# A change to a kernel

A Trainium2 kernel in raw Bass. Each change is traced through the code before it is run; then its result is given, and at the end why.

## The inputs

From the reference program:

~~~python
D_MODEL = 1024
BATCH = 1
SEQ = 128
DEPTH = 2
DEC_BATCH = 1
DEC_SEQ = 256
PAST_LEN = 128
GRID_W = 64
HEAD_DIM = 64
ATTN_SCALE = HEAD_DIM ** -0.5
H_A = 4
W_A = H_A * HEAD_DIM
RET_CHUNK = 64
GN_EPS = 1e-5
H_B = 6
KV_B = 2
W_B = H_B * HEAD_DIM
KV_W_B = KV_B * HEAD_DIM
WINDOW = 128
BAND_BLOCK = 128
ROPE_BASE = 10000.0
H_C = 6
W_C = H_C * HEAD_DIM
NA_ROWS = 8
NA_COLS = 16
NA_QBLK = 16
NA_KCOLS = 32
MIX_WIDTH = W_A + W_B + W_C
SPLIT_POINTS = (W_A, 2 * W_A, 3 * W_A, 4 * W_A, 4 * W_A + W_B, 4 * W_A + W_B + KV_W_B,
                4 * W_A + W_B + 2 * KV_W_B, 4 * W_A + W_B + 2 * KV_W_B + W_C,
                4 * W_A + W_B + 2 * KV_W_B + 2 * W_C)
IN_WIDTH = 4 * W_A + W_B + 2 * KV_W_B + 3 * W_C
N_EXPERTS = 64
TOP_K = 6
N_GROUPS = 8
TOPK_GROUPS = 4
D_EXPERT = 256
D_SHARED = 256
ROUTE_SCALE = 2.5
MOE_BLOCK = 128
ALPHA = (2 * DEPTH) ** 0.25
BETA = (8 * DEPTH) ** -0.25
LN_EPS = 1e-5
NEG_INF = -1e30
~~~

The reference program's inputs, by name, type and shape:

~~~text
x_prompt: float32 [1, 128, 1024]
x_sample: float32 [1, 256, 1024]
state_ret_fwd: float32 [1, 2, 4, 64, 64]
state_ret_bwd: float32 [1, 2, 4, 64, 64]
cache_win_k: float32 [1, 2, 2, 128, 64]
cache_win_v: float32 [1, 2, 2, 128, 64]
cache_na_k: float32 [1, 2, 6, 128, 64]
cache_na_v: float32 [1, 2, 6, 128, 64]
c: float32 [1, 1024]
c_ctx: float32 [1024]
w_in: float32 [2, 1024, 2816]
w_out: float32 [2, 1024, 1024]
ret_decay_fwd: float32 [2, 4]
ret_decay_bwd: float32 [2, 4]
ret_gn_g: float32 [2, 256]
ret_gn_b: float32 [2, 256]
win_sink: float32 [2, 6]
na_rpb: float32 [2, 6, 15, 31]
w_mod: float32 [2, 1024, 6144]
b_mod: float32 [2, 6144]
ln1_g: float32 [2, 1024]
ln1_b: float32 [2, 1024]
ln2_g: float32 [2, 1024]
ln2_b: float32 [2, 1024]
w_router: float32 [2, 1024, 64]
b_router: float32 [2, 64]
w_expert_gu: float32 [2, 64, 1024, 512]
w_expert_down: float32 [2, 64, 256, 1024]
w_shared_gu: float32 [2, 1024, 512]
w_shared_down: float32 [2, 256, 1024]
~~~

## The kernel

This version passes the check below. Parts that the changes do not touch are left out, as marked.

~~~python
import numpy as np
import concourse.bass as bass
from concourse import mybir
from contextlib import ExitStack
F32 = mybir.dt.float32
F32R = mybir.dt.float32r
I32 = mybir.dt.int32
ALU = mybir.AluOpType
ACT = mybir.ActivationFunctionType
AX = mybir.AxisListType
P = 128
DM = 1024
KD = DM // P
DEPTH = 2
TILES = 3
TOK = TILES * P
HD = 64
CH = 512
W_IN = 2816
QA, KA, VA, GA, QB, KB, VB, QC, KC, VC = 0, 256, 512, 768, 1024, 1408, 1536, 1664, 2048, 2432
H_A, H_B, H_C = 4, 6, 6
SCALE = HD ** -0.5
ALPHA = float((2 * DEPTH) ** 0.25)
EPS = 1e-5
# ... lines 25 to 27 left out
E = 64
# ... lines 29 to 32 left out
NG = 4
ND = 2
UN = 4
MODC = 6 * DM // CH
# ... lines 37 to 44 stand in the diff
    p = np.arange(P)[:, None]
# ... lines 46 to 60 left out
    c0 = np.clip(qc - 8, 0, 48)
# ... lines 62 to 80 left out
    put("empty", np.tile([1.0 * FAR, 1.0 * FAR, 0.0], E)[None, :])
# ... lines 82 to 88 stand in the diff
    names += [("qkT", b) for b in range(15)] + [("kctxT", 0), ("kctxT", 1)]
    for h in range(H_A):
# ... lines 91 to 104 left out
    names += [("sgu", t) for t in range(TILES)]
    for t in range(TILES):
        names += [("shT", t), ("sy", t, 0), ("sy", t, 1)]
# ... lines 108 to 115 stand in the diff
    soft = [(m, t, h) for t in range(TILES) for m in "BC" for h in (0, 3)]
    with ExitStack() as ctx:
        begins = {}
        def sb(name, cols, dt=F32, rows=P):
# ... lines 120 to 122 left out
        def rounded(name, base, cols, at=0):
# ... lines 124 to 127 left out
        ring = [sb(f"ring{i}", KD * CH) for i in range(NG)]
# ... lines 129 to 131 left out
        rows = sb("rows", DM)
        condT = sb("condT", KD * 2)[:].rearrange("p (k c) -> p k c", c=2)
# ... lines 134 to 136 left out
        psum = [ctx.enter_context(nc.psum_tensor(f"bank{i}", [P, 512], F32)) for i in range(8)]
# ... lines 138 to 140 left out
        class Carve:
            def __init__(self, base, at=0):
                self.base, self.at = base, at
            def __call__(self, n):
                self.at += n
                assert self.at <= self.base.shape[1], self.at
# ... lines 147 to 154 stand in the diff
        qkT = c(15 * TOK).rearrange("p (b t) -> p b t", b=15)
        c = Carve(A, TILES * DM)
        xg = [c(DM), c(DM)]
# ... lines 158 to 162 left out
        table = c(TILES * E * 3).rearrange("p (t e v) -> p t e v", t=TILES, e=E)
# ... lines 164 to 177 left out
        gn = c(2 * 256)
# ... lines 179 to 188 left out
        down = [c(2 * DM).rearrange("p (k n) -> p k n", k=2) for _ in range(ND)]
        gateb = c(2 * DM).rearrange("p (c d) -> p c d", c=2)
        lnb = c(2 * DM).rearrange("p (r d) -> p r d", r=2)
# ... lines 192 to 216 left out
        slot_idx = sb("slot_idx", 2 * (E + 2), I32)[:].rearrange("p (v e) -> p v e", v=2)
        slot_w = sb("slot_w", E)
        now_idx = [sb(f"now_idx{i}", 1, I32) for i in range(4)]
        c = Carve(cmisc)
# ... lines 221 to 228 stand in the diff
                ("cst_loaded", "tokens_loaded", "cond_loaded", "cond_turned", "cond_done", "far_set"))
            blk0 = c0.enter_context(nc.Block())
            @blk0.sync
            def _(sp):
# ... lines 233 to 235 left out
                sp.dma_start(cond[0:KD, :], a["c_ctx"].rearrange("(k p) -> k p", p=P)).then_inc(cond_loaded, 16)
                sp.dma_start(cond[KD:2 * KD, :], a["c"][0].rearrange("(k p) -> k p", p=P)).then_inc(cond_loaded, 16)
# ... lines 238 to 254 left out
        with ExitStack() as lctx:
            l = lctx.enter_context(nc.Fori(0, DEPTH))
            def at_layer(name):
                return a[name][bass.ds(l, 1)]
# ... lines 259 to 261 left out
            def sem(name):
                layer_sems.append(lctx.enter_context(nc.semaphore(name)))
                return layer_sems[-1]
            full = [sem(f"bank_full{i}") for i in range(8)]
            free = [sem(f"bank_free{i}") for i in range(8)]
            ring_ready = [sem(f"ring_ready{i}") for i in range(NG)]
# ... lines 268 to 274 stand in the diff
            bias_loaded, bias_masked = sem("bias_loaded"), sem("bias_masked")
            small_ready, gn_ready = sem("small_ready"), sem("gn_ready")
            dneg_ready, softplus_ready, lg_ready = sem("dneg_ready"), sem("softplus_ready"), sem("lg_ready")
            act_step = sem("act_step")
            decay_raw, decay_cut, decay_ready = sem("decay_raw"), sem("decay_cut"), sem("decay_ready")
            pa_ready, zeta_ready, kz_ready = sem("pa_ready"), sem("zeta_ready"), sem("kz_ready")
            qx_raw, qx_ready, state_ready = sem("qx_raw"), sem("qx_ready"), sem("state_ready")
            var_ready, root_ready, gate_ready, ya_written = sem("var_ready"), sem("root_ready"), sem("gate_ready"), sem("ya_written")
            neg_ready, sinkx_ready, exp_done = sem("neg_ready"), sem("sinkx_ready"), sem("exp_done")
            probT_ready, y_written, yT_ready = sem("probT_ready"), sem("y_written"), sem("yT_ready")
            b_ready, x_ready, lvar_ready, lroot_ready = sem("b_ready"), sem("x_ready"), sem("lvar_ready"), sem("lroot_ready")
            wr_loaded, xm_saved, score_ready, mask_ready = sem("wr_loaded"), sem("xm_saved"), sem("score_ready"), sem("mask_ready")
            most_ready, xg_zeroed = sem("most_ready"), sem("xg_zeroed")
            table_empty, entries_ready, entries_sent, table_loaded = (
# ... lines 289 to 295 stand in the diff
                        ("slots_ready", "gathered0", "gathered1", "xT_full", "xT_ready",
# ... lines 297 to 299 left out
            MAIN, OVER = pass_sems("main"), pass_sems("over")
# ... lines 301 to 306 left out
            def done(eng, name):
                b, n = groups[name]
                eng.wait_ge(full[b], n + 1)
                return psum[b]
            def give(ins, name):
                ins.then_inc(free[groups[name][0]], 1)
# ... lines 313 to 315 left out
            soft_of = {g: s for g, s in enumerate(soft)}
            last_c1 = max(g for g, s in enumerate(soft) if s[:2] == ("C", 1))
            ring_base = [(CHUNKS - i + NG - 1) // NG for i in range(NG)]
# ... lines 319 to 328 stand in the diff
                        done(sp, last_use[n - NG])
# ... lines 330 to 341 stand in the diff
                        for name, w in (("ret_gn_g", 256), ("ret_gn_b", 256), ("b_router", E), ("win_sink", H_B),
# ... lines 343 to 349 stand in the diff
                        kv = kctx.rearrange("p (h d) -> p h d", d=HD)
# ... lines 351 to 361 left out
                def load_bias(t):
                    rp = at_layer("na_rpb")
                    for rr in range(2):
                        r = 2 * t + 1 - rr
# ... lines 366 to 386 stand in the diff
                sp.wait_ge(yT_ready, 8)
                sp.wait_ge(caches_stored, 64)
                sp.wait_ge(states_stored, 32)
                sp.dma_start(down[0], at_layer("w_shared_down").rearrange("a (k p) n -> p (a k) n", p=P)).then_inc(down_ready[0], 16)
                sp.dma_start(wr, at_layer("w_router").rearrange("a (k p) e -> p (a k) e", p=P)).then_inc(wr_loaded, 16)
# ... lines 392 to 423 left out
                sp.dma_start(scratch_x.rearrange("(t p) d -> p t d", p=P), xm).then_inc(xm_saved, 16)
                expert_loads(MAIN, 0)
                sp.wait_ge(most_ready, 1)
                with sp.If(sp.value_load(most[0:1, 0:1], min_val=0, max_val=TOK) > P):
                    sp.wait_ge(MAIN["pass_done"], 1)
                    expert_loads(OVER, 0)
                    sp.wait_ge(OVER["pass_done"], 1)
                    expert_loads(OVER, 1)
# ... lines 432 to 445 stand in the diff
                ident, flip, ones, before = const("ident"), const("flip"), const("ones"), const("before")
                def begin(name):
                    assert next(turn) == name, name
                    b, n = groups[name]
                    if n > 0:
                        pe.wait_ge(free[b], n)
                    return psum[b]
                def end(ins, name):
                    ins.then_inc(full[groups[name][0]], 1)
# ... lines 455 to 463 stand in the diff
                    for c_ in range(2):
                        for f in range(2):
                            spread(("m", which, c_, f, 0), sc + c_, CH * f, CH)
# ... lines 467 to 472 left out
                def turn_x(which):
                    for t in range(TILES):
                        for g in range(2):
                            name = ("xT", which, t, g)
                            bank = begin(name)
# ... lines 478 to 499 stand in the diff
                        ins = pe.matmul(bank[:, 0:cols], xmT[:, k, P * t:P * t + P], w[:, k, 0:cols],
                                        start=(k == 0), stop=(k == KD - 1))
# ... lines 502 to 505 left out
                for b, col in enumerate(qk_cols):
                    bank = begin(("qkT", b))
                    for t in range(TILES):
                        src = ksw[:, t, :] if col is None else h[:, t, col:col + P]
# ... lines 510 to 527 left out
                for hh in range(H_A):
# ... lines 529 to 534 left out
                    for t in (1, 2):
# ... lines 536 to 538 left out
                        for r in range(2):
# ... lines 540 to 545 stand in the diff
                    for hh in range(H_A):
# ... lines 547 to 578 left out
                def mix(g):
# ... lines 580 to 582 left out
                    for i in range(3):
                        bank = begin(("pT", g, i))
# ... lines 585 to 590 stand in the diff
                        pe.wait_ge(probT_ready, 3 * g + i + 1)
# ... lines 592 to 599 left out
                    end(ins, ("pv", g))
# ... lines 601 to 608 stand in the diff
                for b, col in enumerate(y_cols):
                    bank = begin(("yT", b))
# ... lines 611 to 616 stand in the diff
                    for t in range(TILES):
                        w = chunk(MODC + INC + n)
# ... lines 619 to 711 left out
                with pe.If(pe.value_load(most[0:1, 0:1], min_val=0, max_val=TOK) > P):
# ... lines 713 to 718 stand in the diff
                def link(ins):
# ... lines 720 to 736 stand in the diff
                dec = small[:, DEC:DEC + 8]
                link(dve.tensor_scalar(dneg, dec, -1.0, None, ALU.mult))
# ... lines 739 to 741 left out
# ... lines 742 to 747 stand in the diff
                            tiles = (0,) if c_ == 0 else (1, 2)
# ... lines 749 to 753 left out
                            dve.wait_ge(free[groups[("m", which, c_, f, 0)][0]], groups[("m", which, c_, f, 0)][1] + 1)
# ... lines 755 to 761 left out
                for i, (n, t) in enumerate(HG):
                    if i % 2 == 0:
                        cols = min(CH, W_IN - CH * n)
# ... lines 765 to 770 left out
                r1, r2, r3, r4 = (rt[:, 256 * i:256 * i + 256].rearrange("p (h d) -> p h d", h=8) for i in range(4))
# ... lines 772 to 853 left out
                def weigh(g):
# ... lines 855 to 865 left out
                    dve.sem_inc(free[groups[("pv", g)][0]], 1)
                    dve.sem_inc(y_written, 1)
                for g in range(len(soft) + 1):
                    if g < len(soft):
# ... lines 870 to 901 stand in the diff
                dve.wait_ge(score_ready, 1)
                link(dve.tensor_tensor(sel[:, :, 0:E], score, small[:, 0:E].unsqueeze(1).to_broadcast([P, TILES, E]), ALU.add))
# ... lines 904 to 950 left out
                dve.sem_inc(free[groups[("pos",)][0]], 1)
                dve.tensor_copy(most[:, 0:1], wsum[:, 4:5]).then_inc(most_ready, 1)
                def shared_tail(t):
                    bank = done(dve, ("shT", t))
                    link(dve.tensor_copy(shT, bank[:, 0:2 * P].rearrange("p (k t) -> p k t", k=2)))
                    dve.sem_inc(free[groups[("shT", t)][0]], 1)
                    dve.sem_inc(shT_ready, 1)
                    dve.wait_ge(xm_saved, 16)
# ... lines 959 to 964 stand in the diff
                    if t >= 2:
                        done(dve, ("shT", t - 2))
                    link(dve.tensor_tensor(hid_s[t % 2], sg_s[t], bank[:, F:2 * F], ALU.mult))
                    dve.sem_inc(free[groups[("sgu", t)][0]], 1)
# ... lines 969 to 974 stand in the diff
                    if p:
                        dve.wait_ge(MAIN["pass_done"], 1)
                    if q:
                        dve.wait_ge(S["pass_done"], q)
                    else:
                        dve.sem_inc(S["hid_ready"], 2)
# ... lines 981 to 989 stand in the diff
# ... lines 990 to 993 left out
                        dve.tensor_copy(ys[s][:, CH:DM], psum[6][:, :]).then_inc(S["ys_ready"], 1)
                    def low_weights(it, i, j):
                        dve.wait_ge(S["wh_ready"], it * (2 * UN) + (2 * (b + i) + j + 1))
                        half = slice(4 * j, 4 * j + 4)
                        dve.tensor_tensor(w_lo[i % UN][:, half, :], ring_view(i % UN)[:, half, :], w_hi[j].bitcast(F32), ALU.subtract).then_inc(S["wl_ready"], 1)
# ... lines 999 to 1031 left out
                with dve.If(dve.value_load(most[0:1, 0:1], min_val=0, max_val=TOK) > P):
# ... lines 1033 to 1057 stand in the diff
                act.activation(lg, lg, ACT.Ln, bias=1.0).then_inc(softplus_ready, 1)
                bank = done(act, ("gn",))
                give(act.activation(gn, bank[:, :], ACT.Copy), ("gn",))
                act.wait_ge(free[groups[("gn",)][0]], groups[("gn",)][1] + 1)
                act.sem_inc(gn_ready, 1)
# ... lines 1063 to 1072 left out
                for i, (n, t) in enumerate(HG):
                    if i % 2 == 1:
                        cols = min(CH, W_IN - CH * n)
# ... lines 1076 to 1084 left out
                for r, ramp in enumerate(("from_start", "from_end")):
                    for hh in range(H_A):
                        p0 = 64 * (hh % 2)
                        act.activation(qx[p0:p0 + 64, r, hh // 2, :], const(ramp)[p0:p0 + 64, :], ACT.Exp,
                                       scale=lg[p0:p0 + 64, 4 * r + hh:4 * r + hh + 1]).then_inc(act_step, 1)
                act.wait_ge(act_step, 11)
                act.sem_inc(qx_raw, 1)
                for hh in range(H_A):
                    if hh:
                        act.wait_ge(decay_ready, hh)
                    act.activation(decay_f, const("absdiff"), ACT.Exp, scale=lg[:, hh:hh + 1]).then_inc(decay_raw, 1)
                    act.activation(decay_b, const("absdiff"), ACT.Exp, scale=lg[:, 4 + hh:5 + hh]).then_inc(decay_raw, 1)
                    if hh == 0:
                        for g, n in ((0, 4), (1, 1)):
                            bank = done(act, ("kctxT", g))
                            give(act.activation(kctxT[:, 4 * g:4 * g + n, :], bank[:, 0:P * n].rearrange("p (b k) -> p b k", b=n),
                                                ACT.Copy), ("kctxT", g))
                            act.wait_ge(free[groups[("kctxT", g)][0]], groups[("kctxT", g)][1] + 1)
# ... lines 1103 to 1110 stand in the diff
                        nk = P if t == 0 else 3 * P
                        for i in range(3):
                            bank = done(act, ("pT", g - 1, i))
                            give(act.activation(probT[:, i, 0:nk], bank[:, 0:nk], ACT.Copy), ("pT", g - 1, i))
                            act.wait_ge(free[groups[("pT", g - 1, i)][0]], groups[("pT", g - 1, i)][1] + 1)
                            act.sem_inc(probT_ready, 1)
                    if g < len(soft):
# ... lines 1118 to 1120 left out
                        for i in range(3):
                            c_ = 3 * g + i
# ... lines 1123 to 1125 left out
                        if m == "B":
                            act.wait_ge(sinkx_ready, sum(s[0] == "B" for s in soft[:g + 1]))
                            act.activation(sinke[:, 3 * g:3 * g + 3], sinkx[:, 3 * g:3 * g + 3], ACT.Exp).then_inc(act_step, 1)
                            act.wait_ge(act_step, 11 + sum(s[0] == "B" for s in soft[:g + 1]))
                        for i in range(3):
# ... lines 1131 to 1136 stand in the diff
                    act.wait_ge(free[groups[("yT", b)][0]], groups[("yT", b)][1] + 1)
# ... lines 1138 to 1144 stand in the diff
                        for f in range(2):
                            bank = done(act, ("b", which, r, f))
                            dst = (gateb[:, r, :] if r < 2 else lnb[:, r - 2, :])[:, CH * f:CH * f + CH]
# ... lines 1148 to 1157 stand in the diff
                act.activation(score, bank[:, 0:TILES * E].rearrange("p (t e) -> p t e", t=TILES), ACT.Sigmoid).then_inc(score_ready, 1)
                act.wait_ge(score_ready, 1)
                act.sem_inc(free[groups[("logit",)][0]], 1)
# ... lines 1161 to 1203 left out
                with act.If(act.value_load(most[0:1, 0:1], min_val=0, max_val=TOK) > P):
# ... lines 1205 to 1213 stand in the diff
                    pool.wait_ge(bias_loaded, 32 * H_C * (t + 1))
                    nm = const("na_mask").unsqueeze(1).to_broadcast([P, H_C, 256])
                    pool.tensor_tensor(nab, nab, nm, ALU.add).then_inc(bias_masked, 1)
                mask_bias(0)
                for hh in range(H_A):
                    pool.wait_ge(decay_raw, 2 * hh + 2)
                    pool.affine_select(out=decay_f, in_=decay_f, compare_op=ALU.is_ge, fill=0.0, base=-P,
                                       pattern=[[1, TOK]], channel_multiplier=-1)
# ... lines 1222 to 1227 stand in the diff
                    pool.indirect_dma_start(slots, bass.IndirectOffsetOnAxis(ap=place_i[:, j:j + 1], axis=0),
# ... lines 1229 to 1231 left out
                pool.dma_start(table.rearrange("p t e v -> p t (e v)"), slots.rearrange("(t p e) v -> p t (e v)", p=P, e=E)).then_inc(table_loaded, 16)
# ... lines 1233 to 1238 left out
                def expert_pass(S, q):
# ... lines 1240 to 1278 left out
                    pool.sem_inc(S["pass_done"], 1)
                expert_pass(MAIN, 0)
                pool.wait_ge(most_ready, 1)
                with pool.If(pool.value_load(most[0:1, 0:1], min_val=0, max_val=TOK) > P):
                    expert_pass(OVER, 0)
# ... lines 1284 to 1289 stand in the diff
            nc.gpsimd.dma_reset(range(numbers[0], numbers[-1] + 1))
# ... lines 1291 to 1324 left out
~~~

## The check

Each version is built for the chip and then run in the instruction-level simulator with its race detector on. The run must end, and the outputs must be finite and agree with the reference within bounds. A version can fail by a data race, a semaphore race, a deadlock, NaN or inf, wrong values, a read of memory that it has not written, or a refusal by the build. The simulator fills memory that was never written with NaN and refuses most reads of bytes that still belong to an earlier tile.

## Change 1, to the kernel above

~~~diff
--- before.py
+++ after.py
@@ -37,8 +37,9 @@
 INC = (W_IN + CH - 1) // CH
 OUTC = DM // CH
 CHUNKS = MODC + INC + OUTC + 1
-NROW = 17
-LN_ROW, SMALL_ROW = 12, 16
+EARLY = 4
+LATE = MODC - EARLY
+LN_ROW, SMALL_ROW, BIAS_ROW, LATE_ROW, OUT_ROW = 4, 8, 32, 64, 96
 SINK, DEC = 64, 70
 CONSTS = {}
 def constants():
@@ -82,7 +83,7 @@
     return np.ascontiguousarray(np.concatenate(parts, 1))
 NCONST = constants().shape[1] - 3 * E
 def psum_groups():
-    names = [("mod", n) for n in range(MODC)] + [("small",), ("gn",)]
+    names = [("mod", n) for n in range(EARLY)] + [("small",), ("gn",)]
     names += [("m", 0, c, f, w) for c in range(2) for f in range(2) for w in range(2)]
     names += [("xT", 0, t, g) for t in range(TILES) for g in range(2)]
     names += [("h", n, t) for n in range(INC) for t in range(TILES)]
@@ -108,8 +109,11 @@
     uses = [0] * 8
     out = {}
     for n, name in enumerate(names):
-        out[name] = (n % 8, uses[n % 8])
-        uses[n % 8] += 1
+        out[name] = (n % 7, uses[n % 7])
+        uses[n % 7] += 1
+    for n in range(EARLY, MODC):
+        out[("mod", n)] = (7, uses[7])
+        uses[7] += 1
     return out, names, uses
 def build(nc, a, o):
     groups, order, bank_uses = psum_groups()
@@ -147,8 +151,7 @@
                 return self.base[:, self.at - n:self.at]
         c = Carve(A)
         xm = c(TILES * DM).rearrange("p (t d) -> p t d", t=TILES)
-        raw, bmod, stage0, stage1 = c(DM), c(DM), c(CH), c(CH)
-        stage = [stage0, stage1]
+        stage = [rows[OUT_ROW:OUT_ROW + 2, CH * i:CH * i + CH] for i in range(2)]
         cond = c(P)
         c = Carve(A)
         h = c(TILES * W_IN).rearrange("p (t d) -> p t d", t=TILES)
@@ -221,8 +224,11 @@
         lg, dneg, small, zeta = c(8), c(8), c(80), c(8)
         mx, neg, den, sinkx, sinke, recip = c(36), c(36), c(36), c(36), c(36), c(36)
         mean, var = c(12), c(12)
-        bn, bnag, rstd = c(12), c(2), c(1)
-        mod_row = {"sh1": 0, "sc1": 2, "g1": 4, "sh2": 6, "sc2": 8, "g2": 10}
+        bn, bnag, rstd, shift = c(12), c(2 * TILES), c(TILES), c(TILES)
+        mod_row = {"sh1": 0, "sc1": 2, "g1": LATE_ROW, "sh2": LATE_ROW + 2, "sc2": LATE_ROW + 4, "g2": LATE_ROW + 6}
+        def mod_dst(n):
+            r = 2 * (n // 2) if n < EARLY else LATE_ROW + 2 * (n // 2) - EARLY
+            return rows[r:r + 2, CH * (n % 2):CH * (n % 2) + CH]
         with ExitStack() as c0:
             cst_loaded, tokens_loaded, cond_loaded, cond_turned, cond_done, far_set = (
                 c0.enter_context(nc.semaphore(n)) for n in
@@ -268,7 +274,7 @@
             down_ready = [sem(f"down_ready{i}") for i in range(ND)]
             dve_step = sem("dve_step")
             stage_ready, stage_sent = sem("stage_ready"), [sem("stage_sent0"), sem("stage_sent1")]
-            rows_loaded, bmod_loaded, rows_ready = sem("rows_loaded"), sem("bmod_loaded"), sem("rows_ready")
+            rows_loaded, bmod_loaded = sem("rows_loaded"), sem("bmod_loaded")
             xm_ready, xmT_ready = sem("xm_ready"), sem("xmT_ready")
             h_dve, h_act, rope_done, qkT_ready = sem("h_dve"), sem("h_act"), sem("rope_done"), sem("qkT_ready")
             ctx_loaded, kctxT_ready = sem("ctx_loaded"), sem("kctxT_ready")
@@ -289,7 +295,9 @@
                 sem("table_empty"), sem("entries_ready"), sem("entries_sent"), sem("table_loaded"))
             ssilu_done, shid_ready, shT_ready = sem("ssilu_done"), sem("shid_ready"), sem("shT_ready")
             caches_stored, states_stored, experts_done = sem("caches_stored"), sem("states_stored"), sem("experts_done")
-            back = [sem("rows_back0"), sem("rows_back1")]
+            back = [sem(f"rows_back{t}") for t in range(TILES)]
+            x_pool, rows_summed, shift_ready, normal_ready, scaled_ready = (
+                sem("x_pool"), sem("rows_summed"), sem("shift_ready"), sem("normal_ready"), sem("scaled_ready"))
             idx_seen = sem("idx_seen")
             def pass_sems(tag):
                 return {n: sem(f"{n}_{tag}") for n in
@@ -319,10 +327,15 @@
             down_base = [1, 0]
             def ring_view(i):
                 return ring[i][:].rearrange("p (k n) -> p k n", k=KD)
+            rr = [ring[i][:].rearrange("p (k d) -> p k d", d=DM) for i in range(NG)]
+            back_in = [[(rr[0], 0, 4), (rr[1][:, 0:2, :], 4, 2)],
+                       [(rr[2], 0, 4), (rr[3][:, 0:2, :], 4, 2)],
+                       [(rr[1][:, 2:4, :], 0, 2), (rr[3][:, 2:4, :], 2, 2), (down[0], 4, 2)]]
+            back_rows = [[dst[:, j, :] for dst, k0, n in back_in[t] for j in range(n)] for t in range(TILES)]
             @blk.sync
             def _(sp):
-                last_use = ([("mod", i) for i in range(MODC)] + [("h", i, 2) for i in range(INC)] +
-                            [("y", i, 2) for i in range(OUTC)] + [("sgu", 2)])
+                last_use = ([("mod", i) for i in range(EARLY)] + [("h", i, 2) for i in range(INC)] +
+                            [("mod", i) for i in range(EARLY, MODC)] + [("y", i, 2) for i in range(OUTC)] + [("sgu", 2)])
                 def load_chunk(n, src, w=CH):
                     s = n % NG
                     if n >= NG:
@@ -330,12 +343,11 @@
                     sp.dma_start(ring_view(s)[:, :, 0:w], src).then_inc(ring_ready[s], 16)
                 def chunks(name):
                     return at_layer(name).rearrange("a (k p) n -> p (a k) n", p=P)
-                for i in range(MODC):
+                for i in range(EARLY):
                     load_chunk(i, chunks("w_mod")[:, :, CH * i:CH * i + CH])
                     if i == 1:
-                        bm = at_layer("b_mod").rearrange("a (r d) -> (a r) d", r=6)
-                        for c_ in range(2):
-                            sp.dma_start(bmod[c_:12:2, :], bm).then_inc(bmod_loaded, 16)
+                        sp.dma_start(rows[BIAS_ROW:BIAS_ROW + 6, :], at_layer("b_mod").rearrange("a (r d) -> (a r) d", r=6)
+                                     ).then_inc(bmod_loaded, 16)
                         for r, name in enumerate(("ln1_g", "ln1_b", "ln2_g", "ln2_b")):
                             sp.dma_start(rows[LN_ROW + r:LN_ROW + r + 1, :], at_layer(name)).then_inc(rows_loaded, 16)
                         at = 0
@@ -343,7 +355,7 @@
                                         ("ret_decay_fwd", H_A), ("ret_decay_bwd", H_A)):
                             sp.dma_start(rows[SMALL_ROW:SMALL_ROW + 1, at:at + w], at_layer(name)).then_inc(rows_loaded, 16)
                             at += w
-                    if i == 5:
+                    if i == 3:
                         at, n = CONSTS["empty"]
                         for t in range(TILES):
                             sp.dma_start(slots.rearrange("(t p e) v -> t p (e v)", p=P, e=E)[t], a["consts"][:, at:at + n]).then_inc(table_empty, 16)
@@ -366,21 +378,31 @@
                         for hh in range(H_C):
                             src = bass.AP(rp.tensor, rp.offset + (hh * 15 * 31 + (7 - r) * 31 + 15 - 63), [[1, 64], [31, 4], [1, 64]])
                             sp.dma_start(nab[64 * rr:64 * rr + 64, hh, :].rearrange("p (r c) -> p r c", r=4), src).then_inc(bias_loaded, 16)
-                load_bias(0)
+                def load_late(i):
+                    n = EARLY + i
+                    load_chunk(EARLY + INC + i, chunks("w_mod")[:, :, CH * n:CH * n + CH])
                 for i in range(INC):
                     w = min(CH, W_IN - CH * i)
-                    load_chunk(MODC + i, chunks("w_in")[:, :, CH * i:CH * i + w], w)
-                for i in range(OUTC):
-                    load_chunk(MODC + INC + i, chunks("w_out")[:, :, CH * i:CH * i + CH])
+                    load_chunk(EARLY + i, chunks("w_in")[:, :, CH * i:CH * i + w], w)
+                    if i == 3:
+                        load_bias(0)
+                for i in range(4):
+                    load_late(i)
                 sp.wait_ge(h_dve, h_on_dve)
                 sp.wait_ge(h_act, h_on_act)
                 for name, col, nh in (("new_win_k", KB, 2), ("new_win_v", VB, 2), ("new_na_k", KC, 6), ("new_na_v", VC, 6)):
                     sp.dma_start(of_layer(o, name).rearrange("h p d -> p h d"),
                                  h[:, 0, col:col + nh * HD].rearrange("p (h d) -> p h d", d=HD)).then_inc(caches_stored, 16)
+                load_late(4)
+                load_late(5)
                 sp.wait_ge(state_ready, 1)
                 for r, name in enumerate(("new_fwd", "new_bwd")):
                     sp.dma_start(of_layer(o, name).rearrange("h d e -> d h e"),
                                  stout[0:64, 256 * r:256 * r + 256].rearrange("p (h e) -> p h e", h=H_A)).then_inc(states_stored, 16)
+                load_late(6)
+                load_late(7)
+                for i in range(OUTC):
+                    load_chunk(MODC + INC + i, chunks("w_out")[:, :, CH * i:CH * i + CH])
                 done(sp, ("s", last_c1, 2))
                 load_bias(1)
                 load_chunk(CHUNKS - 1, chunks("w_shared_gu"))
@@ -432,14 +454,11 @@
                     sp.nop()
                 sp.wait_ge(experts_done, 1)
                 for t in range(TILES):
-                    if t == 2:
-                        sp.wait_ge(x_ready, 4)
                     src = scratch_y.rearrange("(t p k) d -> t p k d", p=P, k=TOPK)[t]
-                    s = 2 * (t % 2)
-                    sp.dma_start(ring[s][:].rearrange("p (k d) -> p k d", d=DM), src[:, 0:4, :]).then_inc(back[t % 2], 16)
-                    sp.dma_start(ring[s + 1][:].rearrange("p (k d) -> p k d", d=DM)[:, 0:2, :], src[:, 4:6, :]).then_inc(back[t % 2], 16)
-                for s in range(2):
-                    sp.wait_ge(back[s], 64 - 32 * s)
+                    for dst, k0, n in back_in[t]:
+                        sp.dma_start(dst, src[:, k0:k0 + n, :]).then_inc(back[t], 16)
+                for t in range(TILES):
+                    sp.wait_ge(back[t], 16 * len(back_in[t]))
             @blk.tensor
             def _(pe):
                 turn = iter(order)
@@ -455,9 +474,10 @@
                 def chunk(n):
                     pe.wait_ge(ring_ready[n % NG], 16 * (n // NG + 1))
                     return ring_view(n % NG)
-                def spread(name, row, c0, n, k=16):
+                def spread(name, row, c0, n, k=8):
                     bank = begin(name)
-                    end(pe.matmul(bank[:, 0:n], ident[0:k, row:row + 1].to_broadcast([k, P]), rows[0:k, c0:c0 + n],
+                    lo = LATE_ROW if row >= LATE_ROW else 0
+                    end(pe.matmul(bank[:, 0:n], ident[lo:lo + k, row:row + 1].to_broadcast([k, P]), rows[lo:lo + k, c0:c0 + n],
                                   start=True, stop=True), name)
                 def spread_mod(which):
                     sc, sh = (mod_row["sc1"], mod_row["sh1"]) if which == 0 else (mod_row["sc2"], mod_row["sh2"])
@@ -478,22 +498,39 @@
                             for k in range(4):
                                 ins = pe.transpose(bank[:, P * k:P * k + P], xm[:, t, P * (4 * g + k):P * (4 * g + k + 1)], ident)
                             end(ins, name)
-                for n in range(MODC):
-                    w = chunk(n)
+                def modulation(n, c_, k0, bank):
+                    w = ring_view(c_ % NG)
+                    for k in (k0, k0 + 1):
+                        pe.matmul(bank[0:2, :], condT[:, k, :], w[:, k, :], start=(k == 0), stop=False)
+                    if k0 + 2 == KD:
+                        r = BIAS_ROW + n // 2
+                        end(pe.matmul(bank[0:2, :], ident[BIAS_ROW:BIAS_ROW + 6, r:r + 1].to_broadcast([6, 2]),
+                                      rows[BIAS_ROW:BIAS_ROW + 6, CH * (n % 2):CH * (n % 2) + CH], start=False, stop=True), ("mod", n))
+                def late_step(i):
+                    n, k0 = EARLY + i // 4, 2 * (i % 4)
+                    if k0 == 0:
+                        chunk(EARLY + INC + i // 4)
+                        if i:
+                            pe.wait_ge(free[7], i // 4)
+                    modulation(n, EARLY + INC + i // 4, k0, psum[7])
+                for n in range(EARLY):
+                    chunk(n)
                     bank = begin(("mod", n))
-                    for k in range(KD):
-                        ins = pe.matmul(bank[0:2, :], condT[:, k, :], w[:, k, :], start=(k == 0), stop=(k == KD - 1))
-                    end(ins, ("mod", n))
-                pe.wait_ge(rows_ready, 1)
+                    if n == 0:
+                        pe.wait_ge(bmod_loaded, 16)
+                    for k0 in range(0, KD, 2):
+                        modulation(n, n, k0, bank)
+                for s in range(2):
+                    pe.wait_ge(stage_sent[s], 16 * (EARLY // 2))
                 pe.wait_ge(rows_loaded, 160)
-                spread(("small",), SMALL_ROW, 512, E + 14, 17)
-                spread(("gn",), SMALL_ROW, 0, 512, 17)
+                spread(("small",), SMALL_ROW, 512, E + 14, 9)
+                spread(("gn",), SMALL_ROW, 0, 512, 9)
                 spread_mod(0)
                 pe.wait_ge(xm_ready, 1)
                 turn_x(0)
                 pe.wait_ge(xmT_ready, 6)
                 for n, t in HG:
-                    w = chunk(MODC + n)
+                    w = chunk(EARLY + n)
                     cols = min(CH, W_IN - CH * n)
                     bank = begin(("h", n, t))
                     for k in range(KD):
@@ -540,6 +577,8 @@
                             ins = pe.matmul(out, qx[p0:p0 + 64, r, g, P * (t - 1):P * t], s0[p0:p0 + 64, r, g, :],
                                             start=False, stop=(r == 1))
                     end(ins, ("oA", hh))
+                    late_step(2 * hh)
+                    late_step(2 * hh + 1)
                 bank = begin(("state",))
                 pe.wait_ge(kz_ready, 1)
                 for r in range(2):
@@ -585,6 +624,8 @@
                         for j in range(nb):
                             ins = pe.transpose(bank[:, P * j:P * j + P], prob[:, i, P * j:P * j + P], ident)
                         end(ins, ("pT", g, i))
+                    if g < len(soft) - 1:
+                        late_step(2 * H_A + 2 * g + 3)
                     bank = begin(("pv", g))
                     for i in range(3):
                         hh = h0 + i
@@ -601,8 +642,11 @@
                 for g in range(len(soft) + 1):
                     if g < len(soft):
                         scores(g)
+                        late_step(2 * H_A + 2 * g)
                     if g:
                         mix(g - 1)
+                    else:
+                        late_step(2 * H_A + 1)
                 pe.wait_ge(y_written, len(soft))
                 pe.wait_ge(ya_written, 1)
                 y_cols = [QA, QA + P, QB, QB + P, QB + 2 * P, QC, QC + P, QC + 2 * P]
@@ -611,6 +655,8 @@
                     for t in range(TILES):
                         ins = pe.transpose(bank[:, P * t:P * t + P], h[:, t, col:col + P], ident)
                     end(ins, ("yT", b))
+                for s in range(2):
+                    pe.wait_ge(stage_sent[s], 16 * (MODC // 2))
                 spread_norm(0)
                 pe.wait_ge(yT_ready, 8)
                 for n in range(OUTC):
@@ -713,6 +759,12 @@
                     expert_pass(OVER, 0)
                     expert_pass(OVER, 1)
                     pe.nop()
+                for t in range(TILES):
+                    pe.wait_ge(back[t], 16 * len(back_in[t]))
+                    for f in range(2):
+                        for k in range(3):
+                            ins = pe.matmul(psum[2 * t + f][:, :], ident, back_rows[t][k][:, CH * f:CH * f + CH], start=(k == 0), stop=(k == 2))
+                    ins.then_inc(rows_summed, 1)
             @blk.vector
             def _(dve):
                 steps = [0]
@@ -720,17 +772,13 @@
                     steps[0] += 1
                     ins.then_inc(dve_step, 1)
                     dve.wait_ge(dve_step, steps[0])
-                for n in range(MODC):
+                for n in range(EARLY):
                     bank = done(dve, ("mod", n))
                     if n >= 2:
                         dve.wait_ge(stage_sent[n % 2], 16 * (n // 2))
-                    dve.tensor_copy(stage[n % 2][0:2, :], bank[0:2, :]).then_inc(stage_ready, 1)
+                    dve.tensor_copy(stage[n % 2], bank[0:2, :]).then_inc(stage_ready, 1)
                     dve.wait_ge(stage_ready, n + 1)
                     dve.sem_inc(free[groups[("mod", n)][0]], 1)
-                dve.wait_ge(bmod_loaded, 32)
-                for s in range(2):
-                    dve.wait_ge(stage_sent[s], 16 * MODC // 2)
-                dve.tensor_tensor(rows[0:12, :], raw[0:12, :], bmod[0:12, :], ALU.add).then_inc(rows_ready, 1)
                 bank = done(dve, ("small",))
                 link(dve.tensor_copy(small[:, 0:E + 14], bank[:, 0:E + 14]))
                 dve.sem_inc(free[groups[("small",)][0]], 1)
@@ -742,6 +790,10 @@
                 dve.tensor_tensor(lg, zeta, lg, ALU.subtract).then_inc(lg_ready, 1)
                 def modulate(which):
                     for c_ in range(2):
+                        if which and c_ == 0:
+                            dve.wait_ge(x_pool, 1)
+                        if which and c_ == 1:
+                            dve.wait_ge(x_ready, 2)
                         for f in range(2):
                             bank = done(dve, ("m", which, c_, f, 0))
                             cols = slice(CH * f, CH * f + CH)
@@ -870,32 +922,39 @@
                         peak(g)
                     if g:
                         weigh(g - 1)
-                def norm(which, t, source):
+                def statistics(t, source):
                     c_ = 0 if t == 0 else 1
                     z = xm[:, t, :]
-                    source(z, gateb[:, c_, :])
+                    source(t, z, gateb[:, c_, :])
                     link(dve.scalar_tensor_tensor(out=z, in0=x[:, t, :], scalar=ALPHA, in1=z, op0=ALU.mult, op1=ALU.add))
                     for f in range(2):
                         ins = dve.bn_stats(bn[:, 6 * f:6 * f + 6], z[:, CH * f:CH * f + CH])
                     link(ins)
-                    link(dve.bn_aggr(bnag, bn))
-                    dve.tensor_scalar(rstd, bnag[:, 1:2], EPS, None, ALU.add).then_inc(lvar_ready, 1)
+                    link(dve.bn_aggr(bnag[:, 2 * t:2 * t + 2], bn))
+                    dve.tensor_scalar(rstd[:, t:t + 1], bnag[:, 2 * t + 1:2 * t + 2], EPS, None, ALU.add).then_inc(lvar_ready, 1)
+                def scale_shift(which, t):
                     dve.wait_ge(lroot_ready, TILES * which + t + 1)
-                    link(dve.reciprocal(rstd, rstd))
-                    link(dve.tensor_scalar(z, z, bnag[:, 0:1], rstd, ALU.subtract, ALU.mult))
-                    link(dve.tensor_tensor(z, z, lnb[:, 0, :], ALU.mult))
-                    dve.tensor_tensor(x[:, t, :], z, lnb[:, 1, :], ALU.add).then_inc(x_ready, 1)
+                    link(dve.reciprocal(rstd[:, t:t + 1], rstd[:, t:t + 1]))
+                    dve.tensor_scalar(shift[:, t:t + 1], bnag[:, 2 * t:2 * t + 1], rstd[:, t:t + 1], -1.0, ALU.mult, ALU.mult).then_inc(shift_ready, 1)
+                def norm(which, source):
+                    for t in range(TILES):
+                        statistics(t, source)
+                        if t:
+                            scale_shift(which, t - 1)
+                    scale_shift(which, TILES - 1)
+                    for t in range(1, TILES):
+                        dve.wait_ge(normal_ready, TILES * which + t + 1)
+                        link(dve.tensor_tensor(xm[:, t, :], xm[:, t, :], lnb[:, 0, :], ALU.mult))
+                        dve.tensor_tensor(x[:, t, :], xm[:, t, :], lnb[:, 1, :], ALU.add).then_inc(x_ready, 1)
                 dve.wait_ge(caches_stored, 64)
                 dve.wait_ge(b_ready, 8)
-                for t in range(TILES):
-                    def from_psum(z, g, t=t):
-                        for n in range(OUTC):
-                            bank = done(dve, ("y", n, t))
-                            cols = slice(CH * n, CH * n + CH)
-                            link(dve.tensor_tensor(z[:, cols], bank[:, :], g[:, cols], ALU.mult))
-                            dve.sem_inc(free[groups[("y", n, t)][0]], 1)
-                    norm(0, t, from_psum)
-                dve.wait_ge(x_ready, TILES)
+                def from_psum(t, z, g):
+                    for n in range(OUTC):
+                        bank = done(dve, ("y", n, t))
+                        cols = slice(CH * n, CH * n + CH)
+                        link(dve.tensor_tensor(z[:, cols], bank[:, :], g[:, cols], ALU.mult))
+                        dve.sem_inc(free[groups[("y", n, t)][0]], 1)
+                norm(0, from_psum)
                 modulate(1)
                 link(dve.memset(sel[:, :, E:E + 2], BIG))
                 link(dve.memset(grp[:, :, 8:12], BIG))
@@ -959,6 +1018,10 @@
                     for f in range(2):
                         bank = done(dve, ("sy", t, f))
                         give(dve.tensor_copy(xm[:, t, CH * f:CH * f + CH], bank[:, :]), ("sy", t, f))
+                def take_slots(S, p):
+                    dve.wait_ge(table_loaded, 16)
+                    dve.tensor_copy(slot_idx[:, :, 0:E], table[:, p, :, 0:2].rearrange("p e v -> p v e"))
+                    dve.tensor_copy(slot_w[:], table[:, p, :, 2]).then_inc(S["slots_ready"], 1)
                 for t in range(TILES):
                     bank = done(dve, ("sgu", t))
                     dve.wait_ge(ssilu_done, t + 1)
@@ -969,6 +1032,7 @@
                     dve.sem_inc(shid_ready, 1)
                     if t:
                         shared_tail(t - 1)
+                take_slots(MAIN, 0)
                 shared_tail(TILES - 1)
                 def expert_pass(S, q, p):
                     b, bx = q * E, q * (E + 1)
@@ -981,9 +1045,8 @@
                         dve.sem_inc(S["hT_ready"], 1)
                         dve.sem_inc(S["ys_ready"], 1)
                         dve.sem_inc(S["xT_ready"], 1)
-                    dve.wait_ge(table_loaded, 16)
-                    dve.tensor_copy(slot_idx[:, :, 0:E], table[:, p, :, 0:2].rearrange("p e v -> p v e"))
-                    dve.tensor_copy(slot_w[:], table[:, p, :, 2]).then_inc(S["slots_ready"], 1)
+                    if p:
+                        take_slots(S, p)
                     dve.wait_ge(S["slots_ready"], q + 1)
                     def rows_out(it, i):
                         s = i % 2
@@ -1033,25 +1096,32 @@
                     expert_pass(OVER, 0, 1)
                     expert_pass(OVER, 1, 2)
                     dve.nop()
-                for t in range(TILES):
-                    def from_rows(z, g, t=t):
-                        s = 2 * (t % 2)
-                        dve.wait_ge(back[t % 2], 32 * (t // 2 + 1))
-                        r4 = ring[s][:].rearrange("p (k d) -> p k d", d=DM)
-                        r2 = ring[s + 1][:].rearrange("p (k d) -> p k d", d=DM)
-                        for k in range(4):
-                            link(dve.tensor_tensor(z, z, r4[:, k, :], ALU.add))
-                        for k in range(2):
-                            link(dve.tensor_tensor(z, z, r2[:, k, :], ALU.add))
-                        link(dve.tensor_tensor(z, z, g, ALU.mult))
-                    norm(1, t, from_rows)
-                dve.wait_ge(x_ready, 2 * TILES)
+                def from_rows(t, z, g):
+                    dve.wait_ge(back[t], 16 * len(back_in[t]))
+                    for k in (3, 4, 5):
+                        link(dve.tensor_tensor(z, z, back_rows[t][k], ALU.add))
+                    dve.wait_ge(rows_summed, t + 1)
+                    for f in range(2):
+                        cols = slice(CH * f, CH * f + CH)
+                        ins = dve.tensor_tensor(z[:, cols], z[:, cols], psum[2 * t + f][:, :], ALU.add)
+                    link(ins)
+                    link(dve.tensor_tensor(z, z, g, ALU.mult))
+                norm(1, from_rows)
+                dve.wait_ge(x_ready, 4)
+                dve.wait_ge(x_pool, 2)
             @blk.scalar
             def _(act):
-                for n in range(MODC):
+                for n in range(EARLY):
                     act.wait_ge(stage_ready, n + 1)
-                    r = 2 * (n // 2)
-                    act.dma_start(raw[r:r + 2, CH * (n % 2):CH * (n % 2) + CH], stage[n % 2][0:2, :]).then_inc(stage_sent[n % 2], 16)
+                    act.dma_start(mod_dst(n), stage[n % 2]).then_inc(stage_sent[n % 2], 16)
+                def late_rows(i):
+                    n = EARLY + i
+                    bank = done(act, ("mod", n))
+                    act.wait_ge(stage_sent[n % 2], 16 * (n // 2))
+                    act.activation(stage[n % 2], bank[0:2, :], ACT.Copy).then_inc(stage_ready, 1)
+                    act.wait_ge(stage_ready, n + 1)
+                    act.sem_inc(free[7], 1)
+                    act.dma_start(mod_dst(n), stage[n % 2]).then_inc(stage_sent[n % 2], 16)
                 act.wait_ge(dneg_ready, 1)
                 act.activation(lg, dneg, ACT.Exp).then_inc(act_step, 1)
                 act.wait_ge(act_step, 1)
@@ -1103,8 +1173,10 @@
                             act.sem_inc(kctxT_ready, 1)
                 act.wait_ge(h_dve, h_on_dve)
                 act.activation(h[:, :, GA:GA + 256], h[:, :, GA:GA + 256], ACT.Silu).then_inc(gate_ready, 1)
+                late_rows(0)
                 act.wait_ge(var_ready, 1)
                 act.activation(var, var, ACT.Sqrt).then_inc(root_ready, 1)
+                late_rows(1)
                 for g in range(len(soft) + 1):
                     if g:
                         m, t, h0 = soft[g - 1]
@@ -1131,6 +1203,8 @@
                             name = ("s", g, i)
                             act.wait_ge(free[groups[name][0]], groups[name][1] + 1)
                         act.sem_inc(exp_done, 1)
+                    if g % 2 == 0 and g >= 2:
+                        late_rows(g // 2 + 1)
                 for b in range(8):
                     bank = done(act, ("yT", b))
                     give(act.activation(xmT[:, b, :], bank[:, 0:TOK], ACT.Copy), ("yT", b))
@@ -1138,7 +1212,8 @@
                     act.sem_inc(yT_ready, 1)
                 def norm_rows(which):
                     if which:
-                        act.wait_ge(x_ready, TILES)
+                        act.wait_ge(x_ready, 2)
+                        act.wait_ge(x_pool, 1)
                     else:
                         act.wait_ge(states_stored, 32)
                     for r in range(4):
@@ -1148,10 +1223,18 @@
                             give(act.activation(dst, bank[:, :], ACT.Copy), ("b", which, r, f))
                             act.wait_ge(free[groups[("b", which, r, f)][0]], groups[("b", which, r, f)][1] + 1)
                             act.sem_inc(b_ready, 1)
+                def norm(which):
+                    for t in range(TILES + 1):
+                        if t < TILES:
+                            act.wait_ge(lvar_ready, TILES * which + t + 1)
+                            act.activation(rstd[:, t:t + 1], rstd[:, t:t + 1], ACT.Sqrt).then_inc(lroot_ready, 1)
+                        if t:
+                            s = t - 1
+                            act.wait_ge(shift_ready, TILES * which + t)
+                            act.activation(xm[:, s, :], xm[:, s, :], ACT.Identity, scale=rstd[:, s:s + 1], bias=shift[:, s:s + 1]
+                                           ).then_inc(normal_ready, 1)
                 norm_rows(0)
-                for t in range(TILES):
-                    act.wait_ge(lvar_ready, t + 1)
-                    act.activation(rstd, rstd, ACT.Sqrt).then_inc(lroot_ready, 1)
+                norm(0)
                 norm_rows(1)
                 turned(1)
                 bank = done(act, ("logit",))
@@ -1205,9 +1288,7 @@
                     expert_pass(OVER, 0)
                     expert_pass(OVER, 1)
                     act.nop()
-                for t in range(TILES):
-                    act.wait_ge(lvar_ready, TILES + t + 1)
-                    act.activation(rstd, rstd, ACT.Sqrt).then_inc(lroot_ready, 1)
+                norm(1)
             @blk.gpsimd
             def _(pool):
                 def mask_bias(t):
@@ -1222,6 +1303,12 @@
                     pool.affine_select(out=decay_b, in_=decay_b, compare_op=ALU.is_ge, fill=0.0, base=P,
                                        pattern=[[-1, TOK]], channel_multiplier=1).then_inc(decay_cut, 1)
                 mask_bias(1)
+                def gains(which):
+                    pool.wait_ge(normal_ready, TILES * which + 1)
+                    pool.tensor_tensor(xm[:, 0, :], xm[:, 0, :], lnb[:, 0, :], ALU.mult).then_inc(scaled_ready, 1)
+                    pool.wait_ge(scaled_ready, which + 1)
+                    pool.tensor_tensor(x[:, 0, :], xm[:, 0, :], lnb[:, 1, :], ALU.add).then_inc(x_pool, 1)
+                gains(0)
                 pool.wait_ge(table_empty, 16 * TILES)
                 pool.wait_ge(entries_ready, 1)
                 for j in range(TILES * TOPK):
@@ -1284,6 +1371,7 @@
                     expert_pass(OVER, 1)
                     pool.nop()
                 pool.sem_inc(experts_done, 1)
+                gains(1)
             bctx.close()
             numbers = sorted(x.num for x in layer_sems)
             assert numbers == list(range(numbers[0], numbers[-1] + 1))
~~~

### Trace

1. Hunks in order.
- Constants: `EARLY = 4`, `LATE = 8` (`MODC` = 12), and new row positions in `rows`.
- `psum_groups`: ordinary groups rotate over banks 0 to 6; late `("mod", n)` for n = 4..11 sits on bank 7, uses 0..7.
- Carving: `stage` becomes rows 96-97 of `rows`; `raw` and `bmod` go; `bnag`, `rstd` widen, `shift` is new; `mod_dst` is new.
- Semaphores: `rows_ready` goes; `back` grows from two to three; `x_pool`, `rows_summed`, `shift_ready`, `normal_ready`, `scaled_ready` are added.
- SP: load order becomes four early chunks, six `w_in`, eight late, two `w_out`, one `w_shared_gu`; `back_in` splits the returned rows.
- PE: `spread` reads 8 rows; `modulation` adds the bias by a matmul; `late_step` is spread through retention and softmax; identity matmuls sum rows at the end.
- DVE: early staging only; norm split into `statistics` and `scale_shift`; `take_slots` moved.
- ACT: early row DMAs, `late_rows`, normalisation by Identity.
- Pool: `gains` for tile 0.

2. Are the early rows written before `spread`? `mod_dst(n)` gives row 0 for n = 0, 1 and row 2 for n = 2, 3. Each stage half gets two DMAs, so `stage_sent[s]` reaches 32, and PE waits `16 * (EARLY // 2)` = 32. Rows 4-7 and 8 come under `rows_loaded, 160`. The `k=8` and `k=9` reads stay inside rows 0-8. `bmod_loaded` is one DMA, 16, waited for at n = 0. The removed `rows_ready` wait is thus replaced.

3. Are the bias and late-row operands legal and in range? `ident[32:38]` with `rows[32:38]` share start partition 32, and `r = BIAS_ROW + n // 2` is 32..37, a one-hot column. `mod_dst` for n = 4 gives 64 + 4 - 4 = 64; for n = 11, 64 + 10 - 4 = 70. `spread` for row 64 and above reads 64-71. All three starts are multiples of 32, where the Trainium skill puts row tiles.

4. Do the late steps cover each chunk once? `len(soft)` is 3 * 2 * 2 = 12. In retention hh = 0..3 issues 0..7. In the softmax loop g = 0 issues 8, then 9 from the `else`. At g = 1, `scores(1)` is followed by 10, and `mix(0)` issues 2 * 4 + 0 + 3 = 11. At g = 2, 12 follows `scores(2)`, and `mix(1)` issues 13. At g = 11, 30 follows, and `mix(10)` issues 31. All 32 steps appear in ascending order, and accumulation per chunk is k0 = 0, 2, 4, 6.

5. Who frees bank 7? `late_step(i)` at k0 = 0 has `if i: pe.wait_ge(free[7], i // 4)`. The printed increment is in `late_rows`: `act.sem_inc(free[7], 1)`. The DVE loop frees only banks 0-3, for n < 4, and ordinary groups use `n % 7`, hence never bank 7. So chunk j may start only after `late_rows(0)` to `late_rows(j - 1)`.
- Step 4 needs 1: `late_rows(0)`, after ACT's Silu of GA. ACT's printed waits before it concern `h_dve` and the decay, not `oA` of hh = 2 or 3.
- Step 8 needs 2: `late_rows(1)`, after `var_ready`, which wants `oA` for all heads; PE has issued these and steps 4-7 before step 8.
- Step 12 needs 3: `late_rows(2)`.

6. When does ACT run `late_rows(2)`? The line is `if g % 2 == 0 and g >= 2: late_rows(g // 2 + 1)`, standing after the scores' `exp_done` in the loop body. For g = 2 the argument is 2, for g = 12 it is 7. So it runs at the end of ACT's third trip, g = 2. That trip begins with `if g:` and `bank = done(act, ("pT", g - 1, i))`, a wait for `("pT", 1, 0)` to be full.

7. When does PE issue `("pT", 1, i)`? Those transposes are in `mix(1)`, called at PE's g = 2 trip, after `scores(2)` and `late_step(2 * H_A + 2 * g)`, which is `late_step(12)`. By hand:
- PE, g = 1: `scores(1)`, step 10, `mix(0)` with pT(0), step 11 (k0 = 6, so `full[7]` becomes 3), pv(0).
- ACT, g = 1: copies pT(0), exponentials of 1, `exp_done`; no `late_rows`, since 1 is odd.
- PE, g = 2: `scores(2)`, then step 12: `i % 4` = 0, so `pe.wait_ge(free[7], 3)`.
- ACT, g = 2: waits for pT(1, 0); `free[7]` is 2.

8. Can anything break this pair? Each engine takes its queue in order; the wait stands on PE before `mix(1)`, and the LDWEIGHTS pull-ahead that the Trainium skill (TensorE page) describes leaves MATMULs in program order, so transposes behind the wait do not overtake it. No other printed line writes `free[7]` for this stage, and SP and DVE cannot supply it: DVE's `weigh` frees the pv bank, a number below 7. ACT's copy of chunk 2 is available (`full[7]` is 3) but sits behind the pT wait. The counts are fixed by Python loops, so every schedule reaches the same state: PE on `free[7] >= 3`, ACT on the bank of `("pT", 1, 0)`.

9. Remaining places, briefly. Late SP loads wait on `last_use[n - NG]`; load_late(0..3) reuse `w_in` slots, and load_late(4) waits for `("mod", 4)`, which arrives before the stall. `stage_sent` for late n = 4 wants 32, met by the early DMAs. For norm, `x_ready` counts tiles 1 and 2, reaching 2 then 4, while tile 0 has `x_pool` 1 then 2; `modulate(1)` and `norm_rows(1)` wait for both. `back_in[t]` has 2, 2, 3 DMAs and the waits are `16 * len`, with one semaphore per tile. `psum[2 * t + f]` for the sums uses banks 0-5, behind `back`, which follows `experts_done`. None of these is met before the stall in layer 0.

10. Weighing: the cycle between `late_step(12)` and `late_rows(2)` is certain on every schedule and is met in the first layer's softmax stage, before any output is compared. Nothing earlier in the printed lines showed a fault, though a left-out line could hide one. The forecast is a deadlock: PE waits for bank 7 to be drained, ACT waits for a transpose that PE has queued behind that wait.

Verdict before the run: it deadlocks (chance of passing: 4 in 100).

### Result

The version deadlocked.

~~~text
DeadlockException: Deadlock detected!
simulate(): machine quiescent with 18 timeline(s) still parked — deadlock:
  Core 0: PE waits for ACT, ACT waits for PE.
  The program has branches, so an instruction said to be still to come may never run.
  Core 0: PE is stuck at I-1404 (Matmult, kernel.py:504): bank_free7 (Sem121) is 2 and must be >= 3. ACT I-5297 (EventSemaphore, just before kernel.py:1124) adds 1 on each pass of its loop, and ACT is stuck in that loop at I-5342; 7 more instructions would add to it.
  Core 0: ACT is stuck at I-5342 (Activation, kernel.py:1186): bank_full4 (Sem110) is 11 and must be >= 12. PE I-959 (Matmult, kernel.py:480) adds 1 on each pass of its loop, and PE is stuck in that loop at 
~~~

## Trying a fix

Steps 5 to 7 found it: `bank_free7` at 2 needing 3 is PE's `late_step(12)`; `bank_full4` at 11 needing 12 is ACT's wait for `("pT", 1, 0)` before `late_rows(2)`. Chunk 2 is complete one trip earlier, so its drain belongs at the end of ACT's odd trips.

~~~diff
--- before.py
+++ after.py
@@ -1204,6 +1204,6 @@
                             act.wait_ge(free[groups[name][0]], groups[name][1] + 1)
                         act.sem_inc(exp_done, 1)
-                    if g % 2 == 0 and g >= 2:
-                        late_rows(g // 2 + 1)
+                    if g % 2:
+                        late_rows(g // 2 + 2)
                 for b in range(8):
                     bank = done(act, ("yT", b))
~~~

Trips 1, 3, ..., 11 now drain late chunks 2 to 7. Each chunk's last step follows the `pT` transposes that ACT has already copied in that trip, and PE's next chunk starts one trip later, so the cycle is gone for all six. Counts stay at eight drains, and `stage_sent` still reaches 96. The main risk is a later fault in the new norm, row sums or left-out lines, which the deadlock kept from running. Chance of passing: 82 in 100.

The patched version passed the check.

The run confirms that the patched version completes and agrees with the reference; it was not run on a chip. The patch cures the fault and gives up no part of the interleave. "for all six" is false: chunks 3 to 7 wait on `free[7]` for the drains of chunks 2 to 6, so five waits were closed, and chunk 7's drain has no such wait. Even trips could drain too, ahead of `if g:`.

## Why change 1 failed

The rule comes from the code: with two in-order engines, the increment that a wait needs must not stand behind a wait for work queued after the first wait. Before the change every `("mod", n)` group was filled by PE and drained by DVE in start loops, ahead of the softmax, so no `pT` wait stood before a drain. A chip would hang too, since the waits sit in in-order streams (not run there).

The trace in hindsight. The forecast was right; steps 5 to 8 decided it.

Step 9 is false in "None of these is met before the stall in layer 0": `load_late(0)` to `load_late(2)` and the `stage_sent` wait of 32 for n = 4 are all met before it, since PE had passed steps 8 to 11, which read the chunk of `load_late(2)`, and ACT had run `late_rows(0)`.

Step 5 is incomplete in "ACT's printed waits before it concern `h_dve` and the decay": ACT also waits on `dneg_ready`, `("gn",)` and `("kctxT", g)`. Its claim that `var_ready` wants `oA` for all heads rested on left-out DVE lines. The reported value 2 shows that both early drains ran. The norm, return-row and `gains` checks of step 9 were not reached by the failing run; the patched version keeps those lines and passed.

To carry over. When work for one PSUM bank is interleaved into two in-order engine loops, list for each reuse wait the trip in which the draining engine frees the bank, and check that this trip does not first need something the waiting engine issues later.
